# A change to a kernel

A Trainium2 kernel in raw Bass. Each change is traced through the code before it is run; then its result is given, and at the end why.

## The inputs

From the reference program:

~~~python
D_MODEL = 2048
BATCH = 1
SEQ = 256
DEPTH = 2
DEC_BATCH = 8
DEC_SEQ = 1
PAST_LEN = 2048
PAGE_SIZE = 128
MIX_WIDTH = D_MODEL
N_MEM = 256
MEM_HEADS = 4
MEM_HEAD_DIM = 128
MEM_WIDTH = MEM_HEADS * MEM_HEAD_DIM
TOK_WIDTH = MIX_WIDTH - MEM_WIDTH
FOX_HEAD_DIM = 128
FOX_HEADS = TOK_WIDTH // FOX_HEAD_DIM
RWKV_HEAD_DIM = 64
RWKV_HEADS = TOK_WIDTH // RWKV_HEAD_DIM
DECAY_LORA = 96
ICLR_LORA = 96
SHIFT_DIM = 3 * TOK_WIDTH + DECAY_LORA + ICLR_LORA
FOX_IN = 3 * TOK_WIDTH + FOX_HEADS + MEM_WIDTH + MIX_WIDTH
RWKV_IN = SHIFT_DIM + MEM_WIDTH + MIX_WIDTH
FOX_SPLITS = (TOK_WIDTH, 2 * TOK_WIDTH, 3 * TOK_WIDTH, 3 * TOK_WIDTH + FOX_HEADS, 3 * TOK_WIDTH + FOX_HEADS + MEM_WIDTH)
RWKV_SPLITS = (SHIFT_DIM, SHIFT_DIM + MEM_WIDTH)
SHIFT_SPLITS = (TOK_WIDTH, 2 * TOK_WIDTH, 3 * TOK_WIDTH, 3 * TOK_WIDTH + DECAY_LORA)
N_FOX_LAYERS = (DEPTH + 1) // 2
N_RWKV_LAYERS = DEPTH // 2
Q_BLOCK = 128
RMS_EPS = 1e-6
GN_EPS = 64e-5
NEG_INF = -1e30
~~~

The reference program's inputs, by name, type and shape:

~~~text
x_prompt: float32 [1, 256, 2048]
x_sample: float32 [8, 1, 2048]
cache_fox_k: float32 [1, 160, 128, 12, 128]
cache_fox_v: float32 [1, 160, 128, 12, 128]
cache_fox_logf: float32 [1, 160, 128, 12]
cache_mem_k: float32 [2, 8, 256, 4, 128]
cache_mem_v: float32 [2, 8, 256, 4, 128]
state_rwkv_wkv: float32 [1, 8, 24, 64, 64]
state_rwkv_shift: float32 [1, 8, 1, 4800]
page_table: int32 [8, 16]
mem_prompt: float32 [1, 256, 2048]
g_pre: float32 [2, 2048]
g_post: float32 [2, 2048]
g_mem: float32 [2, 2048]
w_mem: float32 [2, 2048, 1024]
w_o: float32 [2, 2048, 2048]
fox_w_in: float32 [1, 2048, 7180]
fox_b_f: float32 [1, 12]
rwkv_w_in: float32 [1, 2048, 7360]
rwkv_mu: float32 [1, 4800]
rwkv_w0: float32 [1, 1536]
rwkv_w_w2: float32 [1, 96, 1536]
rwkv_a0: float32 [1, 1536]
rwkv_w_a2: float32 [1, 96, 1536]
rwkv_k_k: float32 [1, 1536]
rwkv_k_a: float32 [1, 1536]
rwkv_r_k: float32 [1, 1536]
rwkv_ln_w: float32 [1, 1536]
rwkv_ln_b: float32 [1, 1536]
~~~

## The kernel

This version passes the check below. Parts that the changes do not touch are left out, as marked.

~~~python
from contextlib import ExitStack
import numpy as np
import concourse.bass as bass
from concourse import mybir
F32 = mybir.dt.float32
I32 = mybir.dt.int32
ALU = mybir.AluOpType
ACT = mybir.ActivationFunctionType
AX = mybir.AxisListType
P = 128
D = 2048
KT = D // P
NPR = 256
NS = 8
T = NPR + NS
NT = NPR // P
FH = 12
MH = 4
NMEM = 256
PAGES = 16
PAGE_W = FH * 128
RP = 12
LORA = 96
SHT = 38
U = 256
# ... lines 26 to 31 left out
KRING = 4
VRING = 4
AR = 11500
# ... lines 35 to 40 left out
C_ID, C_ONE, C_BO, C_TRI, C_CAUS = 0, 128, 384, 512, 640
# ... lines 42 to 63 left out
M_Q, M_QM0, M_KV, M_G0, M_WO0 = 8, 20, 24, 48, 64
M_LORA, M_QM1, M_RKV, M_G1, M_WO1 = 88, 90, 94, 130, 146
U_MEM = (0, 40)
U_Q, U_QM0, U_KV, U_G0, U_WO0 = 4, 10, 12, 24, 32
U_LORA, U_QM1, U_G1, U_WO1 = 44, 46, 48, 56
def trunk_step(nc, I, O):
    ctx = ExitStack()
    with ctx:
        def sb(name, shape, dt=F32):
            return ctx.enter_context(nc.sbuf_tensor(name, shape, dt))
        sems = {}
        def sem(name):
            if name not in sems:
                sems[name] = ctx.enter_context(nc.semaphore(name))
            return sems[name]
        xT = sb("xT", [P, KT, T])
        hT = sb("hT", [P, KT, T])
        oT = sb("oT", [P, KT, T])
        gT = sb("gT", [P, KT, T])
        wring = sb("wring", [P, 2, KT * U])
# ... lines 84 to 94 left out
        arena = sb("arena", [P, AR])
# ... lines 96 to 98 left out
            def take(self, *shape, parts=P):
                n = int(np.prod(shape))
                a = self.ap[0:parts, self.at:self.at + n]
                self.at += n
                assert self.at <= self.size, (self.at, self.size)
                if len(shape) == 1:
                    return a
                names = "abcd"[:len(shape)]
                return a.rearrange(f"p ({' '.join(names)}) -> p {' '.join(names)}",
                                   **{x: s for x, s in zip(names, shape)})
        psum = ctx.enter_context(nc.psum_tensor("psum", [P, 8, 512], F32))
        A, B, Wp, Y = (psum[:, n, :] for n in (2, 3, 4, 7))
        X = psum[:, 5:7, :]
        gflat = gT[:, :, :].rearrange("p k t -> p (k t)")
        kring = kvr[:, 0:KRING * PAGE_W].rearrange("p (r n) -> p r n", r=KRING)
        vring = kvr[:, KRING * PAGE_W:(KRING + VRING) * PAGE_W].rearrange("p (r n) -> p r n", r=VRING)
        runit = kvr[:, 0:2 * RUNIT].rearrange("p (r n) -> p r n", r=2)
        vunit = kvr[:, 2 * RUNIT:].rearrange("p (r n) -> p r n", r=2)
        ident = cst[:, C_ID:C_ID + P]
        ones = cst[:, C_ONE:C_ONE + P]
        blockones = cst[:, C_BO:C_BO + P]
        r0 = Region(arena, AR)
        qT = r0.take(KT, T)
        kvp = r0.take(4, T)
        lf = r0.take(NS * PAGES * FH)
# ... lines 124 to 138 left out
        rinv = r0.take(2)
        rg = Region(gflat, KT * T)
        qd = rg.take(FH * P)
        qb = rg.take(FH * P)
        Pp = rg.take(2, NPR)
# ... lines 144 to 150 stand in the diff
        dg = r0.take(FH)
        ld = r0.take(FH)
        mb = r0.take(FH)
        pse = r0.take(FH)
        ps = r0.take(FH)
# ... lines 156 to 161 stand in the diff
        pb = r1.take(2, 3, T + 1)
        sx = r1.take(3, T)
        df = r1.take(T)
        lw = r1.take(T)
        aa = r1.take(T)
# ... lines 167 to 179 left out
        s0 = r1.take(2, NS * 64)
# ... lines 181 to 202 left out
        def val(i, per, k):
            return k if i is None else i * per + k
        ahead = ("lv_w", "prepared", "stored_kv", "kv_free", "pair_done", "mix", "rw_out", "gm_out", "pair_stored_p", "y_out")
        def after(n):
            return n + 1
        class Chain:
            def __init__(self, eng, name):
                self.eng, self.s, self.n, self.i, self.per = eng, sem(name), 0, None, 0
            def do(self, ins):
                self.n += 1
                ins.then_inc(self.s, 1)
                self.eng.wait_ge(self.s, val(self.i, self.per, self.n))
            def enter(self, i, per):
                self.i, self.per, self.n0 = i, per, self.n
# ... lines 217 to 222 left out
        def _(sp):
            sp.dma_start(cst[:, :], I["consts"]).then_inc(sem("const_in"), 16)
            sp.dma_start(gflat[:, 0:KT * NMEM], I["memT"].rearrange("p k t -> p (k t)")).then_inc(sem("mem_in0"), 16)
            sp.dma_start(gvec[:, :, :, :].rearrange("p a l k -> p (a l k)"), I["gvec"]).then_inc(sem("vec_in"), 16)
            sp.dma_start(bf[:, :], I["bf"]).then_inc(sem("vec_in2"), 16)
            sp.dma_start(muL[:, :], I["muL"]).then_inc(sem("vec_in3"), 16)
            sp.dma_start(lnv[:, :, :].rearrange("p a b -> p (a b)"), I["lnv"]).then_inc(sem("vec_in5"), 16)
            sp.dma_start(shL[:, :, :], I["shL"]).then_inc(sem("vec_in4"), 16)
            def unit(arr, index, slot):
                dst = wring[:, slot, :]
                if isinstance(index, int):
                    src = arr[index]
                else:
                    src = arr[bass.ds(index, 1)].rearrange("a p n -> (a p) n")
                sp.dma_start(dst[:, 0:src.shape[1]], src).then_inc(sem(f"w_full{slot}"), 16)
            def units(arr, count, m0):
                with sp.Fori(0, count // 2) as i:
                    for j in range(2):
                        index = sp.snap(i * 2 + j)
                        sp.wait_ge(sem("p_done"), val(i, 4, m0 + 2 * j - 2))
# ... lines 243 to 245 left out
            sp.dma_start(xT[:, :, :], I["xT"]).then_inc(sem("x_in"), 16)
            for n in range(2, 4):
                sp.wait_ge(sem("p_done"), 2 * n - 2)
# ... lines 249 to 255 left out
            sp.wait_ge(sem("p_done"), M_MEM[1] + 8 - 2)
            unit(I["wl"], 0, 0)
            sp.wait_ge(sem("p_done"), M_MEM[1] + 8)
            unit(I["wl"], 1, 1)
            sp.wait_ge(sem("p_done"), M_LORA + 1)
            unit(I["wqm1"], 0, 0)
            sp.wait_ge(sem("p_done"), M_LORA + 2)
            unit(I["wqm1"], 1, 1)
# ... lines 264 to 276 stand in the diff
                    sp.wait_ge(sem("p_done"), val(i, 6, M_RKV + 3 * j + 3))
                    pair(a, "wrkv", runit[:, j, :], f"r_full{j}")
                    sp.wait_ge(sem("prepared"), after(val(i, 2, j + 1)))
                    pair(b, "vrkv", vunit[:, j, :], f"v1_full{j}")
                    sp.wait_ge(sem(f"pair_stored{j}"), val(i, 16, 16))
                    pair(c, "s0", s0[:, j, :], f"s0_full{j}")
            sp.wait_ge(sem("pair_done"), after(RP))
# ... lines 284 to 286 left out
        def _(pool):
            pool.dma_start(pts[:, :], I["pt"].rearrange("(a b) -> a b", a=1)).then_inc(sem("pt_in"), 16)
# ... lines 289 to 292 left out
            def k_page(s, g, nth):
# ... lines 294 to 296 left out
                pool.dma_start(kring[:, g % KRING, :],
                               I["ck"][bass.ds(pid, 1)].rearrange("a p n -> (a p) n")).then_inc(sem(f"k_full{g % KRING}"), 16)
                pool.dma_start(lf[:, bass.ds((s * PAGES + g) * FH, FH)],
                               I["cf"][bass.ds(pid, 1)].rearrange("a p n -> (a p) n")).then_inc(sem(f"k_full{g % KRING}"), 16)
            def v_page(s, g, nth):
                if nth is not None:
                    pool.wait_ge(sem("v_used"), nth)
                pid = page_id(s, g)
                pool.dma_start(vring[:, g % VRING, :],
                               I["cv"][bass.ds(pid, 1)].rearrange("a p n -> (a p) n")).then_inc(sem(f"v_full{g % VRING}"), 16)
# ... lines 307 to 311 left out
            with pool.Fori(1, NS - 1) as s:
                for g in range(PAGES):
                    v_page(s, g, s * PAGES + (g - VRING + 1))
                    k_page(s + 1, g, s * PAGES + (PAGES + g - KRING + 1))
            for g in range(PAGES):
# ... lines 317 to 326 stand in the diff
                        pool.wait_ge(sem("ms_free"), val(i, 2, layer * NS + j + 1))
                        for ring, name, full in ((kring, "cmk", "mk_full"), (vring, "cmv", "mv_full")):
# ... lines 329 to 334 stand in the diff
                    o = i * 2 + j
                    for n in range(LEVELS):
                        if n == 0:
                            pool.wait_ge(sem("gm_out"), after(o * 4 + 4))
                        if n == 2:
                            pool.wait_ge(sem("tu_out"), o * LEVELS + 1)
# ... lines 341 to 346 stand in the diff
            def project(i, base_u, m0, rhs, n, width=P, tiles=2, srcs=None):
                for j in range(2):
                    pe.wait_ge(sem(f"w_full{j}"), val(i, 16, 16 * (base_u // 2 + 1)))
                    w = wring[:, j, 0:KT * tiles * width].rearrange("p (k n) -> p k n", k=KT)
                    for t in range(tiles):
                        m = m0 + j * tiles + t
                        pe.wait_ge(sem("p_free"), val(i, 2 * tiles, m + 1))
                        for k in range(KT):
                            last = mm(psum[0:width, m % 2, 0:n], w[:, k, t * width:(t + 1) * width], rhs[:, k, 0:n],
                                      start=(k == 0), stop=(k == KT - 1))
                        last.then_inc(sem("p_done"), 1)
# ... lines 358 to 363 left out
            def memory(layer):
# ... lines 365 to 369 left out
                for h in range(MH):
                    pe.wait_ge(sem("mv_t"), layer * MH + h + 1)
                    pe.wait_ge(sem("mr_out"), layer * MH + h)
# ... lines 373 to 375 left out
            def attend_prompt(h, o, keys, queries, values, causal):
# ... lines 377 to 387 left out
                last.then_inc(sem("at_s"), 1)
# ... lines 389 to 398 left out
                pe.wait_ge(sem("at_o"), o)
                if causal:
                    mm(Y[:, 0:P], values[:, 0, :], PT[:, 0, 0:P], start=True, stop=True)
                q0 = P if causal else 0
                mm(Y[:, q0:NPR], values[:, 0, :], PT[:, 0, q0:NPR], start=True, stop=False)
# ... lines 404 to 413 stand in the diff
                    mm(A[:, 0:n], cst[:, C_TRI:C_TRI + P], lf[:, bass.ds(s * n, n)], start=True, stop=False)
                    mm(A[:, 0:n], ones, Fs, start=False, stop=False)
                    mm(A[:, 0:n].rearrange("p (g h) -> p g h", h=FH), cst[0:FH, C_ONE:C_ONE + P],
# ... lines 417 to 444 stand in the diff
            pe.wait_ge(sem("n_out"), 2)
            with pe.Fori(0, 3) as i:
                project(i, U_Q, M_Q, hT, T)
            project(None, U_QM0, M_QM0, hT, T)
# ... lines 449 to 461 left out
                pe.wait_ge(sem("at_in"), h + 1)
                attend_prompt(h, h, kmT[:, h, :], qh[:, 0, :], vmr[:, :, h, :], False)
            with pe.Fori(0, FH // 2) as i:
# ... lines 465 to 473 left out
                for j in range(2):
                    pe.wait_ge(sem("at_in"), val(i, 2, MH + j + 1))
                    o = i * 2 + (MH + j)
                    attend_prompt(None, o, kvp[:, j, 0:NPR], qh[:, j, 0:NPR], vrow[:, j, :, :], True)
            pe.wait_ge(sem("self_p"), 1)
# ... lines 479 to 487 stand in the diff
                spread_queries("fs", FH, s, 1, 0)
# ... lines 489 to 497 stand in the diff
            sum_squares(2, hT, T)
            memory(1)
            sum_squares(4, hT, T)
            pe.wait_ge(sem("n_out"), 5)
            project(None, U_LORA, M_LORA, hT, T, width=LORA, tiles=1)
            project(None, U_QM1, M_QM1, hT, T)
            for h in range(MH):
# ... lines 505 to 511 stand in the diff
                w = runit[:, b, :].rearrange("p (k n) -> p k n", k=KT)
                def project_part(n):
                    if not fill:
                        return
# ... lines 516 to 518 left out
                    if n % 4 == 0:
                        pe.wait_ge(sem("p_free"), val(i, 6, m + 1))
# ... lines 521 to 523 left out
                    if n % 4 == 3:
                        last.then_inc(sem("p_done"), 1)
                def lora():
# ... lines 527 to 529 left out
                    pe.wait_ge(sem("prepared"), after(at(1, 1)))
# ... lines 531 to 550 left out
                def products(q):
# ... lines 552 to 555 left out
                    pe.wait_ge(sem("rw_out"), after(at(2, 4)))
                    if q >= 2:
                        pe.wait_ge(sem("gm_out"), after(at(4, 4 + q - 1)))
# ... lines 559 to 611 left out
                def outputs(c):
# ... lines 613 to 615 left out
                    pe.wait_ge(sem("y_out"), after(at(2, c)))
# ... lines 617 to 624 left out
                    mm(Y[:, P:2 * P], rows[:, b, c, P:2 * P], v, start=False, stop=True).then_inc(sem("y_y"), 1)
                def group_norm(n):
                    if solve:
                        pe.wait_ge(sem("gn_in"), at(2, n + 1))
                        mm(Y[:, 0:T], blockones, (yT, gdf)[n], start=True, stop=True).then_inc(sem("gn_y"), 1)
# ... lines 630 to 659 left out
            pe.wait_ge(sem("lr_out"), 1)
            pair_step(None, -2, False, False, True)
            pair_step(None, -1, False, True, True)
            with pe.Fori(0, RP // 2 - 1) as i:
                for j in range(2):
# ... lines 665 to 672 stand in the diff
            sum_squares(5, hT, T)
        @block.scalar
        def _(act):
            ac = nc.scalar.activation
            ch = Chain(act, "act_step")
            act.dma_start(wfb, I["wf"]).then_inc(sem("wf_in"), 16)
            act.sem_inc(sem("p_free"), 2)
            def tile_out(i, per, m, dst, n, func=ACT.Copy, scale=1.0, width=P, then=None):
                act.wait_ge(sem("p_done"), val(i, per, m + 1))
                ac(dst, psum[0:width, m % 2, 0:n], func, scale=scale).then_inc(sem("p_free"), 1)
            def dyn(buf, i, k):
                return buf[:, bass.ds(i + k, 1), :].rearrange("p a t -> p (a t)")
            def root(o, buf):
                act.wait_ge(sem("n_ms"), o + 1)
                ac(buf, buf, ACT.Sqrt).then_inc(sem("n_rt"), 1)
            def memory(layer):
                root((0, 3)[layer], rs[:, 0:NMEM])
                for m in range(8):
                    dst = kmT[:, m, :] if m < 4 else kvp[:, m - 4, 0:NMEM]
                    act.wait_ge(sem("p_done"), M_MEM[layer] + m + 1)
                    if m >= 4:
                        ac(dst, psum[:, m % 2, 0:NMEM], ACT.Copy).then_inc(sem("mv_t"), 1)
                        act.wait_ge(sem("mv_t"), layer * MH + m - 3)
                        act.sem_inc(sem("p_free"), 1)
                    else:
                        ac(dst, psum[:, m % 2, 0:NMEM], ACT.Copy).then_inc(sem("p_free"), 1)
                act.wait_ge(sem("p_free"), M_MEM[layer] + 8 + 2)
                act.dma_start(O["mk"][layer], kmT[:, :, :].rearrange("p h t -> p (h t)")).then_inc(sem("stored_mem"), 16)
                act.dma_start(O["mv"][layer].rearrange("p (h t) -> p h t", h=MH), kvp[:, :, 0:NMEM]).then_inc(sem("stored_mem"), 16)
                for h in range(MH):
                    act.wait_ge(sem("mr_t"), layer * MH + h + 1)
                    ac(vmr[:, :, h, :], B[:, 0:NPR].rearrange("p (t n) -> p t n", t=NT), ACT.Copy).then_inc(sem("mr_out"), 1)
                act.wait_ge(sem("stored_mem"), 32 * (layer + 1))
            def attend_prompt(o, causal, dst):
# ... lines 707 to 712 left out
                act.wait_ge(sem("at_y"), o)
                if causal:
                    ac(PT[:, 0, :], B[:, 0:NPR], ACT.Copy)
                    ac(PT[:, 1, P:NPR], B[:, NPR + P:2 * NPR], ACT.Copy).then_inc(sem("at_pt"), 1)
                else:
# ... lines 718 to 723 stand in the diff
                    act.wait_ge(sem("ms_free"), val(i, per, o + 2))
# ... lines 725 to 740 stand in the diff
                for t in range(4):
                    tile_out(i, 4, M_Q + t, dyn(qT, i * 4, t), T, scale=SCALE)
            for t in range(4):
                tile_out(None, 4, M_QM0 + t, qT[:, FH + t, :], T, scale=SCALE)
            act.wait_ge(sem("f_abs"), 1)
            ch.do(ac(ftmp, ftmp, ACT.Exp, scale=-1.0))
            ac(ftmp, ftmp, ACT.Ln, bias=1.0).then_inc(sem("f_ln"), 1)
            act.wait_ge(sem("f_out"), 1)
            act.dma_start(O["lf"], fpT).then_inc(sem("stored_lf"), 16)
            act.wait_ge(sem("f_t"), 1)
            ac(frow.rearrange("p t h -> p (t h)"), B[:, 0:NT * FH], ACT.Copy).then_inc(sem("f_row"), 1)
            act.wait_ge(sem("d_y"), 1)
            ac(dT, A[0:FH, 0:NPR], ACT.Copy).then_inc(sem("d_out"), 1)
            for h in range(MH):
                attend_prompt(h, False, oT[:, FH + h, 0:NPR])
            with act.Fori(0, FH // 2) as i:
                act.wait_ge(sem("stored_kv"), after(val(i, 32, 0)))
                act.wait_ge(sem("kv_free"), after(val(i, 1, 0)))
                for t in range(4):
                    act.wait_ge(sem("p_done"), val(i, 4, M_KV + t + 1))
                    ac(kvp[:, t, :], psum[:, t % 2, 0:T], ACT.Copy)
                    ac((kS, vS)[t // 2][:, bass.ds(i * 2 + t % 2, 1), :].rearrange("p a t -> p (a t)"),
                       psum[:, t % 2, NPR:T], ACT.Copy).then_inc(sem("p_free"), 1)
                act.wait_ge(sem("p_free"), val(i, 4, M_KV + 4 + 2))
                act.sem_inc(sem("kv_out"), 1)
                for n, name in enumerate(("fk", "fv")):
                    act.dma_start(O[name][:, bass.ds(i * (2 * T), 2 * T)],
                                  kvp[:, 2 * n:2 * n + 2, :].rearrange("p a t -> p (a t)")).then_inc(sem("stored_kv"), 16)
                act.wait_ge(sem("vr_t"), val(i, 1, 1))
                act.wait_ge(sem("at_y"), val(i, 2, MH))
                ac(vrow, B.rearrange("p (h t n) -> p h t n", h=2, t=NT), ACT.Copy).then_inc(sem("vr_out"), 1)
                for j in range(2):
                    attend_prompt(i * 2 + (MH + j), True, oT[:, bass.ds(i * 2 + j, 1), 0:NPR].rearrange("p a t -> p (a t)"))
# ... lines 774 to 783 stand in the diff
                    tile_out(i, 4, M_WO0 + t, dyn(oT, i * 4, t), T)
            root(2, rs)
            act.wait_ge(sem("stored_kv"), after(32 * FH // 2))
            memory(1)
            root(4, rs)
            act.wait_ge(sem("lr_free"), 1)
            for t in range(2):
                tile_out(None, 2, M_LORA + t, pb[0:LORA, 0, t, 1:T + 1], T, width=LORA)
            act.wait_ge(sem("lr_s"), 1)
            ac(wlT[0:LORA, 0, :], sx[0:LORA, 0, :], ACT.Tanh)
            ac(wlT[0:LORA, 1, :], sx[0:LORA, 1, :], ACT.Copy).then_inc(sem("lr_out"), 1)
            for t in range(4):
# ... lines 796 to 802 stand in the diff
                vec = lambda n: vunit[:, a, OFF_V + n:OFF_V + n + 1]
                def projected(t):
                    if fill:
                        if t == 0 and j != -2:
                            act.wait_ge(sem("mix"), after(at(1, 1)))
                        tile_out(i, 6, M_RKV + 6 + 3 * j + t, pb[:, b, t, 1:T + 1], T)
                def level(n):
                    if solve:
                        act.wait_ge(sem("lv_w"), after(at(LEVELS, n + 1)))
                        ac(Wsb, Wp, ACT.Copy).then_inc(sem("ws_out"), 1)
                def chain(c):
                    if solve:
# ... lines 815 to 817 left out
                        ac(two(Cn), own(Wp[:, 0:384]), ACT.Copy, scale=-1.0).then_inc(sem("c_out"), 1)
                        act.wait_ge(sem("sa_y"), at(2, c + 1))
                        ac(SA[:, 0:64], Wp[:, 256:320], ACT.Copy)
                        ac(SA[:, 64:P], Wp[:, 448:512], ACT.Copy).then_inc(sem("sa_out"), 1)
                if prepare:
                    act.wait_ge(sem("wa_y"), at(1, 2))
                    ac(lw, A[:, 0:T], ACT.Sigmoid, bias=vec(W0))
                    ac(aa, B[:, 0:T], ACT.Sigmoid, bias=vec(A0)).then_inc(sem("wa_out"), 1)
                level(1)
                level(2)
                if prepare:
                    act.wait_ge(sem("kk_ss"), at(1, 2))
                    ac(kk, A[:, 0:T], ACT.Sqrt).then_inc(sem("kk_rt"), 1)
                projected(0)
                level(3)
                if prepare:
# ... lines 834 to 838 left out
                    ac(lw[:, NPR:T], lw[:, NPR:T], ACT.Exp).then_inc(sem("ex_out"), 1)
# ... lines 840 to 842 left out
                if prepare:
                    for c in range(NT):
                        act.wait_ge(sem("rw_t"), at(2, 2 + c + 1))
                        ac(rows[:, a, c, :], (A, B)[c][:, 0:3 * P], ACT.Copy).then_inc(sem("rw_out"), 1)
# ... lines 847 to 850 left out
                if prepare:
                    act.wait_ge(sem("ss_out"), at(1, 2))
                    act.dma_start(O["ws"][bass.ds(i * 2 + (j + 1), 1)].rearrange("a p n -> (a p) n") if i is not None else O["ws"][j + 1],
                                  s0[:, a, :]).then_inc(sem(f"pair_stored{a}"), 16)
                if solve:
                    act.wait_ge(sem("gn_ms"), at(1, 1))
                    ac(grn, grn, ACT.Sqrt).then_inc(sem("gn_rt"), 1)
# ... lines 858 to 862 left out
            with act.Fori(0, RP // 2 - 1) as i:
                for j in range(2):
                    pair_step(i, j, True, True, True)
            pair_step(None, RP - 2, True, True, False)
            pair_step(None, RP - 1, True, False, False)
# ... lines 868 to 876 stand in the diff
                    tile_out(i, 4, M_WO1 + t, dyn(oT, i * 4, t), T)
            root(5, rs)
            act.wait_ge(sem("x_out"), 2)
            act.dma_start(O["yT"], xT[:, :, :].rearrange("p k t -> p (k t)")).then_inc(sem("stored_y"), 16)
            act.wait_ge(sem("stored_y"), 16)
            act.wait_ge(sem("stored_lf"), 16)
            act.wait_ge(sem("stored_sh"), 16)
            act.wait_ge(sem("stored_kv"), after(32 * FH // 2))
            for j in range(2):
                act.wait_ge(sem(f"pair_stored{j}"), 16 * RP // 2)
            act.wait_ge(sem("pair_stored_p"), after(16 * RP))
        @block.vector
        def _(dve):
            v_ = nc.vector
# ... lines 891 to 896 left out
            def inverse_root(o, n):
                dve.wait_ge(sem("n_ss"), o + 1)
                ts(rs[:, 0:n], A[:, 0:n], 1.0 / D, RMS_EPS, ALU.mult, ALU.add).then_inc(sem("n_ms"), 1)
# ... lines 900 to 909 left out
                dve.wait_ge(sem("at_s"), o + 1)
# ... lines 911 to 919 left out
                last.then_inc(sem("at_p"), 1)
            def memory_prompt(base, q):
                for h in range(MH):
                    dve.wait_ge(sem("at_s"), base + h)
                    v_.tensor_copy(qh[:, 0, 0:NPR], q[:, h, 0:NPR]).then_inc(sem("at_in"), 1)
# ... lines 925 to 937 stand in the diff
                    elif g == ng - 1:
                        last.then_inc(sem("ms_kd"), 1)
            def softmax(x, s, nh, ng, i, per, o):
                g3 = lambda b: b[:, 0:ng * nh].rearrange("p (g h) -> p g h", h=nh)
# ... lines 942 to 951 stand in the diff
                    ch.do(tt(S, S, A[:, 0:ng * nh], ALU.add))
                else:
                    dve.wait_ge(sem("ms_kd"), val(i, per, o + 1))
                v_.tensor_reduce(mx[:, 0:nh], S[:, 0:ng * nh].rearrange("p (g h) -> p h g", h=nh), AX.X, ALU.max)\
                    .then_inc(sem(x + "_mx"), 1)
                dve.wait_ge(sem(x + "_mt"), val(i, per, o + 1))
                ch.do(v_.tensor_reduce(m12[0:nh, :], B[0:nh, 0:P], AX.X, ALU.max))
                ts(dg[0:nh, 0:nh], ident[0:nh, 0:nh], m12[0:nh, 0:1], None, ALU.mult).then_inc(sem(x + "_dg"), 1)
                dve.wait_ge(sem(x + "_mb"), val(i, per, o + 1))
# ... lines 961 to 966 left out
                if fox:
                    dve.wait_ge(sem(x + "_dg"), val(i, per, o + 1))
                tt(g3(S), g3(S), bc(mb), ALU.subtract).then_inc(sem(x + "_sub"), 1)
                dve.wait_ge(sem(x + "_e"), val(i, per, o + 1))
                v_.tensor_reduce(ps[:, 0:nh], Ps[:, 0:ng * nh].rearrange("p (g h) -> p h g", h=nh), AX.X, ALU.add)\
                    .then_inc(sem(x + "_ps"), 1)
                dve.wait_ge(sem(x + "_den"), val(i, per, o + 1))
                if fox:
                    ch.do(tt(rden[:, 0:nh], A[:, 256:256 + nh], pse[:, 0:nh], ALU.add))
                    ch.do(v_.reciprocal(rden[:, 0:nh], rden[:, 0:nh]))
                    ch.do(tt(osum, vS[:, :, bass.ds(s, 1)].rearrange("p h a -> p (h a)"), pse, ALU.mult))
                else:
# ... lines 979 to 986 stand in the diff
                    tt(out, Y[:, 0:nh].unsqueeze(2), rden[:, 0:nh].unsqueeze(2), ALU.mult).then_inc(sem("ms_free"), 1)
            def memory_samples(layer, q):
                with dve.Fori(0, NS // 2) as i:
                    ch.enter(i, 2 * 3)
                    for j in range(2):
                        s = i * 2 + (NPR + j)
                        score("ms", MH, 2, q[:, :, bass.ds(s, 1)],
                              lambda g: dve.wait_ge(sem(f"mk_full{j}"), val(i, 16, 16 * (layer * NS // 2 + 1))),
                              lambda g, h: kring[:, j, g * 512 + h * P:g * 512 + (h + 1) * P], i, 2, layer * NS + j)
                        softmax("ms", None, MH, 2, i, 2, layer * NS + j)
                        finish("ms", None, MH, oT[:, FH:KT, bass.ds(s, 1)], i, 2, layer * NS + j)
                    ch.leave(NS // 2)
            def gated(n, samples):
                dve.wait_ge(sem("ms_free"), samples + 2)
                dve.wait_ge(sem("p_free"), n)
# ... lines 1002 to 1004 left out
            def residual(o, n, layer):
                dve.wait_ge(sem("p_free"), n)
# ... lines 1007 to 1019 left out
            dve.sem_inc(sem("ms_free"), 2)
# ... lines 1021 to 1034 left out
            dve.wait_ge(sem("p_free"), M_QM0 + 4 + 2)
# ... lines 1036 to 1041 left out
                dve.wait_ge(sem("at_s"), val(i, 2, MH))
                v_.tensor_copy(qh[:, :, 0:NPR], qT[:, bass.ds(i * 2, 2), 0:NPR])
                for j in range(2):
                    dve.wait_ge(sem("at_s"), val(i, 2, MH + j))
                    sel = ident[0:FH, bass.ds(i * 2 + j, 1)]
                    ts(dm[:, 0, :], dT, sel, None, ALU.mult)
                    ts(dm[:, 1, :], dT, sel, -1.0, ALU.mult, ALU.mult).then_inc(sem("at_in"), 1)
                    attend_prompt(i * 2 + (MH + j), True)
                dve.wait_ge(sem("at_s"), val(i, 2, MH + 2))
                dve.wait_ge(sem("at_in"), val(i, 2, MH + 2))
                dve.sem_inc(sem("kv_free"), 1)
                ch.leave(FH // 2)
            dve.wait_ge(sem("p_free"), M_KV + 24 + 2)
            dve.wait_ge(sem("at_o"), MH + FH)
            tt(prod[:, 0:FH * NS].rearrange("p (h s) -> p h s", h=FH), qT[:, 0:FH, NPR:T], kS, ALU.mult).then_inc(sem("self_p"), 1)
            dve.wait_ge(sem("self_y"), 1)
            v_.tensor_copy(selfS.rearrange("p h s -> p (h s)"), A[:, 0:FH * NS]).then_inc(sem("self_out"), 1)
            dve.wait_ge(sem("self_out"), 1)
            def column(buf, s):
                return buf[:, 0:FH, NPR + s:NPR + s + 1] if isinstance(s, int) else buf[:, 0:FH, bass.ds(s + NPR, 1)]
            def pages(s, i):
# ... lines 1063 to 1077 stand in the diff
            dve.wait_ge(sem("mem_in1"), 16)
            norm(3, oT, memv, NMEM, gmem(1))
            norm(4, hT, xT, T, gpre(1))
            for n in range(3, 5):
                dve.wait_ge(sem(f"vec_in{n}"), 16)
# ... lines 1083 to 1091 left out
            dve.wait_ge(sem("p_free"), M_LORA + 2 + 2)
            v_.memset(shout[:, SHT - 2:SHT, :], 0.0)
            for x in range(2):
                last = shift(x, LORA, pb[:, 0, x, :], shL[0:LORA, x, :], muL[0:LORA, x:x + 1], shout[0:LORA, SHT - 2 + x, :])
            last.then_inc(sem("lr_s"), 1)
            dve.wait_ge(sem("lr_out"), 1)
            dve.wait_ge(sem("p_free"), M_QM1 + 4 + 2)
# ... lines 1099 to 1105 stand in the diff
                b, a = j % 2, (j + 1) % 2
                o = i * 2 + j if i is not None else j
                col = lambda n: vunit[:, a, OFF_V + n:OFF_V + n + 1]
                r, k, v = (sx[:, x, :] for x in range(3))
                bo = bonus[:, a, :]
# ... lines 1111 to 1115 left out
                def first():
# ... lines 1117 to 1121 left out
                    dve.wait_ge(sem("lv_w"), after(at(LEVELS, 1)))
                    tt(TU[:, :, 0:P], idb, Wp.rearrange("p (q t) -> p q t", q=4), ALU.subtract).then_inc(sem("tu_out"), 1)
                def level(n):
                    if solve:
                        dve.wait_ge(sem("lv_d"), at(LEVELS - 1, n))
                        tt(TU, TU, X.rearrange("p b (q n) -> p (b q) n", q=2), ALU.subtract).then_inc(sem("tu_out"), 1)
                def mix():
                    for name in ("v1_full", "s0_full"):
                        dve.wait_ge(sem(f"{name}{a}"), val(i, 16, 16 * ((j + 1) // 2 + 1)))
                    dve.wait_ge(sem("p_free"), val(i, 6, M_RKV + 3 * j + 6 + 2))
# ... lines 1132 to 1136 left out
                def keys():
                    dve.wait_ge(sem("mix"), after(at(1, 2)))
# ... lines 1139 to 1200 left out
                if solve:
                    dve.wait_ge(sem("y_y"), at(2, 1))
                    v_.tensor_copy(yT[:, 0:P], Y[:, 0:P])
                    dve.wait_ge(sem("pair_stored_p"), after(at(16, 0)))
# ... lines 1205 to 1208 left out
                if prepare:
# ... lines 1210 to 1217 left out
                    tt(s3, s3, zt, ALU.add).then_inc(sem("ss_out"), 1)
# ... lines 1219 to 1234 left out
                if solve:
# ... lines 1236 to 1248 left out
                    dve.sem_inc(sem("pair_done"), 1)
            ch.do(v_.memset(pb[:, :, :, 0:1], 0.0))
            dve.wait_ge(sem("masks_in"), 16)
            pair_step(None, -1, False, True)
            with dve.Fori(0, RP // 2 - 1) as i:
                ch.enter(i, STEPS)
                for j in range(2):
                    pair_step(i, j, True, True)
# ... lines 1257 to 1262 stand in the diff
         "lf": (FH, T), "sh": (P, SHT * 9), "wp": (RP, P, P), "ws": (RP, P, NS * 64)}
def kernel(**inputs):
    import concourse.bacc as bacc
    from concourse.bass_utils import run_bass_kernel_spmd as run
    x = {k: np.asarray(v) for k, v in inputs.items()}
# ... lines 1268 to 1277 left out
    A_["memT"] = tiles(x["mem_prompt"][0].T)
# ... lines 1279 to 1320 left out
    arrays, I, O = {}, {}, {}
    for n, a in A_.items():
        a = np.ascontiguousarray(a)
        arrays["in_" + n] = a
        I[n] = nc.dram_tensor("in_" + n, a.shape, mybir.dt.from_np(a.dtype), kind="ExternalInput").ap()
    for n, shape in _OUTS.items():
        O[n] = nc.dram_tensor("out_" + n, shape, F32, kind="ExternalOutput").ap()
# ... lines 1328 to 1332 left out
    fox = [o[n].reshape(P, FH, T).transpose(2, 1, 0) for n in ("fk", "fv")]
    lf = o["lf"].T
# ... lines 1335 to 1345 left out
~~~

## The check

Each version is built for the chip and then run in the instruction-level simulator with its race detector on. The run must end, and the outputs must be finite and agree with the reference within bounds. A version can fail by a data race, a semaphore race, a deadlock, NaN or inf, wrong values, a read of memory that it has not written, or a refusal by the build. The simulator fills memory that was never written with NaN and refuses most reads of bytes that still belong to an earlier tile.

## Change 1, to the kernel above

~~~diff
--- before.py
+++ after.py
@@ -144,7 +144,7 @@
         PT = rg.take(2, NPR)
         r0.at = base0
         S = r0.take(PAGES * FH)
-        Ps = r0.take(PAGES * FH)
+        Ps = r0.take(PAGES * FH + 32)
         Fs = r0.take(PAGES * FH)
         mx = r0.take(FH)
         m12 = r0.take(1)
@@ -156,6 +156,8 @@
         rden = r0.take(FH)
         osum = r0.take(FH)
         prod = r0.take(P)
+        Osb = r0.take(4 * P, parts=96)
+        mqd, mqb = (kvp.rearrange("p a t -> p (a t)")[:, n * MH * P:(n + 1) * MH * P] for n in range(2))
         r1 = Region(arena, AR)
         qT1 = r1.take(MH, T)
         wlT = r1.take(2, T)
@@ -264,13 +266,15 @@
             def pair(index, name, dst, full):
                 src = I[name][index] if isinstance(index, int) else I[name][bass.ds(index, 1)].rearrange("a p n -> (a p) n")
                 sp.dma_start(dst, src).then_inc(sem(full), 16)
-            sp.wait_ge(sem("ms_free"), 2 * NS + 2)
+            sp.wait_ge(sem("ms_free"), NS + 2)
             for j in range(2):
                 pair(j, "wrkv", runit[:, j, :], f"r_full{j}")
                 pair(j, "vrkv", vunit[:, j, :], f"v1_full{j}")
-                pair(j, "s0", s0[:, j, :], f"s0_full{j}")
             sp.wait_ge(sem("p_done"), M_QM1 + 4)
             sp.dma_start(masks, I["masks"]).then_inc(sem("masks_in"), 16)
+            sp.wait_ge(sem("at_o"), 2 * MH + FH)
+            for j in range(2):
+                pair(j, "s0", s0[:, j, :], f"s0_full{j}")
             with sp.Fori(0, RP // 2 - 1) as i:
                 for j in range(2):
                     a, b, c = sp.snap(i * 2 + (2 + j)), sp.snap(i * 2 + (2 + j)), sp.snap(i * 2 + (2 + j))
@@ -317,10 +321,7 @@
                 v_page(NS - 1, g, (NS - 1) * PAGES + g - VRING + 1)
             pool.wait_ge(sem("k_used"), NS * PAGES)
             pool.wait_ge(sem("v_used"), NS * PAGES)
-            for layer in range(2):
-                if layer == 1:
-                    pool.wait_ge(sem("p_done"), M_WO0 + 16)
-                    pool.dma_start(gflat[:, 0:KT * NMEM], I["memT"].rearrange("p k t -> p (k t)")).then_inc(sem("mem_in1"), 16)
+            def cached_memory(layer):
                 with pool.Fori(0, NS // 2) as i:
                     for j in range(2):
                         row = i * 2 + (layer * NS + j)
@@ -329,6 +330,9 @@
                             pool.dma_start(ring[:, j, 0:1024].rearrange("p (t n) -> p t n", t=2),
                                            I[name][bass.ds(row, 1)].rearrange("a (t p) n -> p (a t) n", p=P))\
                                 .then_inc(sem(f"{full}{j}"), 16)
+            cached_memory(0)
+            pool.wait_ge(sem("p_done"), M_WO0 + 16)
+            pool.dma_start(gflat[:, 0:KT * NMEM], I["memT"].rearrange("p k t -> p (k t)")).then_inc(sem("mem_in1"), 16)
             pool.wait_ge(sem("masks_in"), 16)
             with pool.Fori(0, RP // 2) as i:
                 for j in range(2):
@@ -341,6 +345,8 @@
                         pool.wait_ge(sem("lv_w"), after(o * LEVELS + max(n - 1, 0)))
                         lm = masks[:, K_LM + n * P:K_LM + (n + 1) * P].unsqueeze(1).to_broadcast([P, 4, P])
                         nc.gpsimd.tensor_tensor(NM[:, n % 2, :, :], GM[:, j, :, 0:P], lm, ALU.mult).then_inc(sem("nm_out"), 1)
+            pool.wait_ge(sem("pair_done"), after(RP))
+            cached_memory(1)
         @block.tensor
         def _(pe):
             mm = nc.tensor.matmul
@@ -404,10 +410,11 @@
                 mm(Y[:, q0:NPR], values[:, 1, :], PT[:, 1, q0:NPR], start=False, stop=True).then_inc(sem("at_y"), 1)
             def spread_queries(x, nh, i, per, o):
                 pe.wait_ge(sem(x + "_qd"), val(i, per, o + 1))
+                src = qd if x == "fs" else mqd
                 for c in range(nh // 4):
-                    last = mm((Wp, X[:, 0, :], X[:, 1, :])[c], ones, qd[:, c * 512:(c + 1) * 512], start=True, stop=True)
+                    last = mm((Wp, X[:, 0, :], X[:, 1, :])[c], ones, src[:, c * 512:(c + 1) * 512], start=True, stop=True)
                 last.then_inc(sem(x + "_qb"), 1)
-            def softmax_sample(s, x, nh, fox, i, per, o):
+            def softmax_sample(s, x, nh, fox, i, per, o, between=lambda: None):
                 if fox:
                     pe.wait_ge(sem(x + "_ld"), val(i, per, o + 1))
                     n = PAGES * FH
@@ -417,28 +424,45 @@
                        ld[0:FH, :].unsqueeze(1).to_broadcast([FH, PAGES, FH]), start=False, stop=True).then_inc(sem(x + "_b"), 1)
                 pe.wait_ge(sem(x + "_mx"), val(i, per, o + 1))
                 nc.tensor.transpose(B[0:nh, 0:P], mx[:, 0:nh], ident).then_inc(sem(x + "_mt"), 1)
+                between()
                 pe.wait_ge(sem(x + "_dg"), val(i, per, o + 1))
                 mm(A[:, 256:256 + nh], cst[0:nh, C_ONE:C_ONE + P], dg[0:nh, 0:nh], start=True, stop=True).then_inc(sem(x + "_mb"), 1)
+                between()
+                between()
                 pe.wait_ge(sem(x + "_ps"), val(i, per, o + 1))
                 mm(A[:, 256:256 + nh], ones, ps[:, 0:nh], start=True, stop=True).then_inc(sem(x + "_den"), 1)
-            def weigh_values(nh, ng, fox, full, slots):
-                for g in range(ng):
-                    full(g)
-                    for h in range(nh):
-                        last = mm(Y[:, h:h + 1], slots(g, h), Ps[:, g * nh + h:g * nh + h + 1],
-                                  start=(g == 0 and h == 0), stop=(g == ng - 1), skip_group_check=True)
-                    if fox:
-                        last.then_inc(sem("v_used"), 1)
-                if not fox:
-                    last.then_inc(sem("ms_pv"), 1)
-            def memory_samples(layer):
+            def gates_and_samples(layer, base_u, m0):
                 with pe.Fori(0, NS // 2) as i:
                     for j in range(2):
-                        spread_queries("ms", MH, i, 2, layer * NS + j)
-                        softmax_sample(None, "ms", MH, False, i, 2, layer * NS + j)
-                        weigh_values(MH, 2, False,
-                                     lambda g: pe.wait_ge(sem(f"mv_full{j}"), val(i, 16, 16 * (layer * NS // 2 + 1))),
-                                     lambda g, h: vring[:, j, g * 512 + h * P:g * 512 + (h + 1) * P])
+                        o, parts = layer * NS + j, [0]
+                        w = wring[:, j, :].rearrange("p (k n) -> p k n", k=KT)
+                        def between():
+                            n = parts[0]
+                            parts[0] += 1
+                            t, m = n // 4, m0 + 2 * j + n // 4
+                            if n == 0:
+                                pe.wait_ge(sem(f"w_full{j}"), val(i, 16, 16 * (base_u // 2 + 1)))
+                            if n % 4 == 0:
+                                pe.wait_ge(sem("p_free"), val(i, 4, m + 1))
+                            for k in range(4 * (n % 4), 4 * (n % 4) + 4):
+                                last = mm(psum[:, m % 2, 0:T], w[:, k, t * P:(t + 1) * P], hT[:, k, :],
+                                          start=(k == 0), stop=(k == KT - 1))
+                            if n % 4 == 3:
+                                last.then_inc(sem("p_done"), 1)
+                        spread_queries("ms", MH, i, 2, o)
+                        for _ in range(3):
+                            between()
+                        softmax_sample(None, "ms", MH, False, i, 2, o, between)
+                        between()
+                        pe.wait_ge(sem(f"mv_full{j}"), val(i, 16, 16 * (layer * NS // 2 + 1)))
+                        for g in range(2):
+                            for h in range(MH):
+                                last = mm(Y[:, h:h + 1], vring[:, j, g * 512 + h * P:g * 512 + (h + 1) * P],
+                                          Ps[:, g * MH + h:g * MH + h + 1],
+                                          start=(g == 0 and h == 0), stop=(g == 1), skip_group_check=True)
+                        last.then_inc(sem("ms_pv"), 1)
+                        between()
+                        assert parts[0] == 8
             pe.wait_ge(sem("const_in"), 16)
             memory(0)
             sum_squares(1, hT, T)
@@ -479,9 +503,16 @@
             mm(A[:, 0:FH * NS], ones, prod[:, 0:FH * NS], start=True, stop=True).then_inc(sem("self_y"), 1)
             pe.wait_ge(sem("self_out"), 1)
             def page_values(s):
-                weigh_values(FH, PAGES, True,
-                             lambda g: pe.wait_ge(sem(f"v_full{g % VRING}"), s * (16 * PAGES // VRING) + 16 * (g // VRING + 1)),
-                             lambda g, h: vring[:, g % VRING, h * P:(h + 1) * P])
+                for g in range(PAGES):
+                    pe.wait_ge(sem(f"v_full{g % VRING}"), s * (16 * PAGES // VRING) + 16 * (g // VRING + 1))
+                    for c in range(FH // 4):
+                        last = mm(Y[32 * c:32 * c + 32, :], Ps[:, g * FH + 4 * c:g * FH + 4 * c + 32],
+                                  vring[:, g % VRING, c * 512:(c + 1) * 512], start=(g == 0), stop=(g == PAGES - 1))
+                    last.then_inc(sem("v_used"), 1)
+                pe.wait_ge(sem("o_sb"), s + 1)
+                for c in range(4):
+                    last = nc.tensor.transpose(Wp[:, c * 96:(c + 1) * 96], Osb[:, c * P:(c + 1) * P], ident[0:96, 0:96])
+                last.then_inc(sem("o_t"), 1)
             spread_queries("fs", FH, None, 1, 0)
             softmax_sample(0, "fs", FH, True, None, 1, 0)
             with pe.Fori(1, NS) as s:
@@ -489,9 +520,7 @@
                 page_values(s - 1)
                 softmax_sample(s, "fs", FH, True, s, 1, 0)
             page_values(NS - 1)
-            memory_samples(0)
-            with pe.Fori(0, 4) as i:
-                project(i, U_G0, M_G0, hT, T)
+            gates_and_samples(0, U_G0, M_G0)
             pe.wait_ge(sem("u_out"), 1)
             with pe.Fori(0, 4) as i:
                 project(i, U_WO0, M_WO0, gT, T)
@@ -505,7 +534,6 @@
                 o = MH + FH + h
                 pe.wait_ge(sem("at_in"), o + 1)
                 attend_prompt(h, o, kmT[:, h, :], qh[:, 0, :], vmr[:, :, h, :], False)
-            memory_samples(1)
             def pair_step(i, j, solve, prepare, fill):
                 at = lambda per, k: val(i, 2 * per, per * j + k)
                 b, a = j % 2, (j + 1) % 2
@@ -665,8 +693,7 @@
                     pair_step(i, j, True, True, True)
             pair_step(None, RP - 2, True, True, False)
             pair_step(None, RP - 1, True, False, False)
-            with pe.Fori(0, 4) as i:
-                project(i, U_G1, M_G1, hT, T)
+            gates_and_samples(1, U_G1, M_G1)
             pe.wait_ge(sem("u_out"), 2)
             with pe.Fori(0, 4) as i:
                 project(i, U_WO1, M_WO1, gT, T)
@@ -718,6 +745,9 @@
                     ac(PT[:, :, :].rearrange("p a t -> p (a t)"), B[:, :], ACT.Copy).then_inc(sem("at_pt"), 1)
                 act.wait_ge(sem("at_y"), o + 1)
                 ac(dst, Y[:, 0:NPR], ACT.Copy).then_inc(sem("at_o"), 1)
+            def values_out(s):
+                act.wait_ge(sem("v_used"), s * PAGES + PAGES)
+                ac(Osb, Y[0:96, :], ACT.Copy).then_inc(sem("o_sb"), 1)
             def attend_sample(x, nh, ng, i, per, o):
                 act.wait_ge(sem(x + "_qb"), val(i, per, o + 1))
                 if x == "ms":
@@ -725,16 +755,20 @@
                 else:
                     act.wait_ge(sem("k_used"), val(i, PAGES, PAGES * o))
                 for c in range(nh // 4):
-                    last = ac(qb[:, c * 512:(c + 1) * 512], (Wp, X[:, 0, :], X[:, 1, :])[c], ACT.Copy)
+                    last = ac((qb if x == "fs" else mqb)[:, c * 512:(c + 1) * 512], (Wp, X[:, 0, :], X[:, 1, :])[c], ACT.Copy)
                 last.then_inc(sem(x + "_qbs"), 1)
+                if x == "fs" and i is not None:
+                    values_out(i - 1)
                 act.wait_ge(sem(x + "_sub"), val(i, per, o + 1))
                 if x == "fs":
                     ac(pse, pse, ACT.Exp)
                 ac(Ps[:, 0:nh * ng], S[:, 0:nh * ng], ACT.Exp).then_inc(sem(x + "_e"), 1)
-            def memory_samples(layer):
+            def gates_and_samples(layer, m0):
                 with act.Fori(0, NS // 2) as i:
                     for j in range(2):
                         attend_sample("ms", MH, 2, i, 2, layer * NS + j)
+                        for t in range(2):
+                            tile_out(i, 4, m0 + 2 * j + t, dyn(gT, i * 4, 2 * j + t), T, func=ACT.Silu)
             memory(0)
             root(1, rs)
             with act.Fori(0, 3) as i:
@@ -774,10 +808,8 @@
             attend_sample("fs", FH, PAGES, None, 1, 0)
             with act.Fori(1, NS) as s:
                 attend_sample("fs", FH, PAGES, s, 1, 0)
-            memory_samples(0)
-            with act.Fori(0, 4) as i:
-                for t in range(4):
-                    tile_out(i, 4, M_G0 + t, dyn(gT, i * 4, t), T, func=ACT.Silu)
+            values_out(NS - 1)
+            gates_and_samples(0, M_G0)
             act.wait_ge(sem("u_out"), 1)
             with act.Fori(0, 4) as i:
                 for t in range(4):
@@ -796,7 +828,6 @@
                 tile_out(None, 4, M_QM1 + t, qT1[:, t, :], T, scale=SCALE)
             for h in range(MH):
                 attend_prompt(MH + FH + h, False, oT[:, FH + h, 0:NPR])
-            memory_samples(1)
             def pair_step(i, j, solve, prepare, fill):
                 at = lambda per, k: val(i, 2 * per, per * j + k)
                 b, a = j % 2, (j + 1) % 2
@@ -868,9 +899,7 @@
             act.wait_ge(sem("mix"), after(RP))
             act.dma_start(O["sh"], shout[:, :, :].rearrange("p a b -> p (a b)")).then_inc(sem("stored_sh"), 16)
             act.wait_ge(sem("pair_done"), after(RP))
-            with act.Fori(0, 4) as i:
-                for t in range(4):
-                    tile_out(i, 4, M_G1 + t, dyn(gT, i * 4, t), T, func=ACT.Silu)
+            gates_and_samples(1, M_G1)
             act.wait_ge(sem("u_out"), 2)
             with act.Fori(0, 4) as i:
                 for t in range(4):
@@ -925,13 +954,14 @@
                     attend_prompt(base + h, False)
             def score(x, nh, ng, q, full, page, i, per, o):
                 fox = x == "fs"
-                tt(qd[:, 0:nh * P].rearrange("p (h n) -> p h n", h=nh), ident.unsqueeze(1).to_broadcast([P, nh, P]),
+                q_d, q_b = (qd, qb) if fox else (mqd, mqb)
+                tt(q_d[:, 0:nh * P].rearrange("p (h n) -> p h n", h=nh), ident.unsqueeze(1).to_broadcast([P, nh, P]),
                    q.to_broadcast([P, nh, P]), ALU.mult).then_inc(sem(x + "_qd"), 1)
                 dve.wait_ge(sem(x + "_qbs"), val(i, per, o + 1))
                 for g in range(ng):
                     full(g)
                     for h in range(nh):
-                        last = v_.tensor_tensor_reduce(page(g, h), page(g, h), qb[:, h * P:(h + 1) * P], 1.0, 0.0,
+                        last = v_.tensor_tensor_reduce(page(g, h), page(g, h), q_b[:, h * P:(h + 1) * P], 1.0, 0.0,
                                                        ALU.mult, ALU.add, S[:, g * nh + h:g * nh + h + 1])
                     if fox:
                         last.then_inc(sem("k_used"), 1)
@@ -942,10 +972,13 @@
                 bc = lambda b: b[:, 0:nh].unsqueeze(1).to_broadcast([P, ng, nh])
                 fox = x == "fs"
                 if fox:
-                    lfs = lambda g: lf[:, bass.ds(s * (PAGES * FH) + g * FH, FH)]
                     ch.do(v_.memset(Fs[:, (PAGES - 1) * FH:PAGES * FH], 0.0))
-                    for g in range(PAGES - 2, -1, -1):
-                        ch.do(tt(Fs[:, g * FH:(g + 1) * FH], Fs[:, (g + 1) * FH:(g + 2) * FH], lfs(g + 1), ALU.add))
+                    ch.do(v_.tensor_copy(Fs[:, 0:(PAGES - 1) * FH], lf[:, bass.ds(s * (PAGES * FH) + FH, (PAGES - 1) * FH)]))
+                    n = 1
+                    while n < PAGES:
+                        m = (PAGES - n) * FH
+                        ch.do(tt(Fs[:, 0:m], Fs[:, 0:m], Fs[:, n * FH:], ALU.add))
+                        n *= 2
                     ts(ld[0:FH, :], ident[0:FH, 0:FH], fpT[:, bass.ds(s + NPR, 1)], None, ALU.mult).then_inc(sem(x + "_ld"), 1)
                     dve.wait_ge(sem(x + "_b"), val(i, per, o + 1))
                     dve.wait_ge(sem("k_used"), s * PAGES + PAGES)
@@ -979,8 +1012,10 @@
                     ch.do(v_.reciprocal(rden[:, 0:nh], A[:, 256:256 + nh]))
             def finish(x, s, nh, out, i, per, o):
                 if x == "fs":
-                    dve.wait_ge(sem("v_used"), s * PAGES + PAGES)
-                    ch.do(tt(osum, osum, Y[:, 0:nh], ALU.add))
+                    dve.wait_ge(sem("o_t"), s + 1)
+                    turned = Wp[:, 0:4 * 97].rearrange("p (b x) -> p b x", x=97)[:, :, 0:96:32]
+                    o3 = osum.rearrange("p (c b) -> p b c", b=4)
+                    ch.do(tt(o3, o3, turned, ALU.add))
                     ch.do(tt(out, osum[:, 0:nh].unsqueeze(2), rden[:, 0:nh].unsqueeze(2), ALU.mult))
                 else:
                     dve.wait_ge(sem("ms_pv"), val(i, per, o + 1))
@@ -1063,15 +1098,17 @@
                 score("fs", FH, PAGES, column(qT, s),
                       lambda g: dve.wait_ge(sem(f"k_full{g % KRING}"), s * (32 * PAGES // KRING) + 32 * (g // KRING + 1)),
                       lambda g, h: kring[:, g % KRING, h * P:(h + 1) * P], i, 1, 0)
+            ch.do(v_.memset(Ps[:, PAGES * FH:], 0.0))
             pages(0, None)
             softmax("fs", 0, FH, PAGES, None, 1, 0)
             with dve.Fori(1, NS) as s:
-                ch.enter(s - 1, 24)
+                ch.enter(s - 1, 14)
                 pages(s, s)
                 finish("fs", s - 1, FH, column(oT, s - 1), s, 1, 0)
                 softmax("fs", s, FH, PAGES, s, 1, 0)
                 ch.leave(NS - 1)
             finish("fs", NS - 1, FH, column(oT, NS - 1), None, 1, 0)
+            dve.wait_ge(sem("stored_kv"), after(32 * FH // 2))
             memory_samples(0, qT[:, FH:KT, :])
             gated(M_G0 + 16 + 2, NS)
             residual(2, M_WO0 + 16 + 2, 0)
@@ -1099,7 +1136,6 @@
             dve.wait_ge(sem("mr_out"), 2 * MH)
             memory_prompt(MH + FH, qT1)
             dve.wait_ge(sem("at_o"), 2 * MH + FH)
-            memory_samples(1, qT1)
             dve.wait_ge(sem("vec_in5"), 16)
             def pair_step(i, j, solve, prepare):
                 at = lambda per, k: val(i, 2 * per, per * j + k)
@@ -1257,6 +1293,7 @@
                 ch.leave(RP // 2 - 1)
             pair_step(None, RP - 2, True, True)
             pair_step(None, RP - 1, True, False)
+            memory_samples(1, qT1)
             gated(M_G1 + 16 + 2, 2 * NS)
             residual(5, M_WO1 + 16 + 2, 1)
 _OUTS = {"yT": (P, KT * T), "mk": (2, P, MH * NMEM), "mv": (2, P, MH * NMEM), "fk": (P, FH * T), "fv": (P, FH * T),
~~~

### Trace

1. The hunks, in order.
- Regions: `Ps` grows to 224 columns. `Osb` is new (96 partitions, 512 columns). `mqd`, `mqb` are views of `kvp`.
- SP: `runit`/`vunit` loads wait `ms_free` NS+2. `s0` loads move behind `at_o` 2·MH+FH.
- Pool: `cached_memory(1)` moves behind `pair_done`.
- PE: `gates_and_samples` weaves gate matmuls (banks 0, 1) into the memory samples. `page_values` writes `Y` in three 32-row blocks, then transposes `Osb` into `Wp`. The layer 1 samples move after the pair steps.
- ACT: `values_out` (`o_sb`), gate tiles per sample.
- DVE: doubling sum in `Fs`, `turned` read in `finish`, tail memset, chain count 14, `stored_kv` wait, moved `memory_samples(1)`.

2. Sizes. `kvp` is 4·264 = 1056 columns per partition; two views of 512 use 1024. The last `Ps` slice starts at 15·12+8 = 188 and ends at 220, within 224. The arena total rests on lines left out; `take` asserts it, and the growth is 544 columns.

3. Are the columns past 192 of `Ps` ever unwritten? `ch.do(v_.memset(Ps[:, PAGES * FH:], 0.0))` runs before `pages(0, None)`, whose `fs_qd` PE awaits. Later exps write only 0:192, so the tail stays zero.

4. Do the new value products give the right numbers? Block c puts weight column g·12+4c+r in row 32c+r, against `vring` columns c·512 onward. Row 32c+b at columns b·128..b·128+127 is thus head 4c+b. Other rows are finite surplus. All 96 rows and 512 columns are written before `Y[0:96, :]` is copied.

5. Can the three open groups in bank 7 clear each other? The Trainium skill's PSUM page makes a start clear the bank over only the quadrants written. Blocks at 0, 32, 64 are separate quadrants, and each starts once at g = 0. The starts are legal column tiles.

6. Transposes: chunk b lands at `Wp` column 96b+row. Wanted address: 96b+32c+b = 97b+32c. `turned` takes x = 97 and `0:96:32`, giving exactly 97b+{0,32,64}; 388 columns fit in 512. `osum` viewed as `p b c` matches h = 4c+b. The add has one PSUM input.

7. `Wp` ordering. In trip s, PE spreads queries s into `Wp`, does page values s-1, and awaits `o_sb` ≥ s. ACT copies `Wp` to `qb` before `values_out(s - 1)`; the ScalarE queue is strict FIFO, and the later copy's increment releases PE. The next spread waits `fs_qd`, which DVE sends after the chained read of `turned`. For the last sample, the memory spread waits `ms_qd`, which follows `finish(NS - 1)`.

8. `Y` and `Osb` reuse. PE's next write of `Y` follows `o_sb`. ACT's next write of `Osb` waits `v_used` s·16+16, raised by matmuls issued after the previous transposes; matmuls complete in program order. ACT writes the next `Ps` only after `values_out`, so after the value matmuls.

9. Does the fox loop deadlock? In trip 1 DVE needs `fs_qbs`, which ACT sends before blocking on `v_used` 16; PE then delivers 16, ACT sends `o_sb`, PE sends `o_t`, and `finish(0)` proceeds. Trip 7 is the same, and `values_out(7)` follows the loop. No cycle.

10. Doubling sum: initially Fs[g] = lf[g+1], Fs[15] = 0. Steps 1, 2, 4, 8 make each entry a window of 16, the full suffix. The reads lead the writes by n·12 columns in one ascending pass, and fp32 `tensor_tensor` has no split-half mode. Page `lf` arrivals are covered by the `k_full` waits in `score`.

11. Chain count. Old: 1+15 for `Fs`, 1 for S, 1 for `m12`, 3 for denominator and `osum`, 2 in `finish`, totalling 23; 24 implies one in the unseen lines. New: 6 for `Fs` instead of 16, so 14. It agrees.

12. Gate weaving. Parts: 3, 1, 2, 1, 1 = 8, matching the assert. Tile m = m0+2j+t, with i·4 added in the waits. First trip m = 48, `p_free` ≥ 49; last i = 3, j = 1, t = 1 gives m = 63, `p_free` ≥ 64. Could PE block ACT? Tile 1 begins between `ms_mb` and `ms_ps`, needing only tile m-2, which ACT emptied after the preceding sample. ACT's wait for `ms_sub` needs `ms_mb`, issued before that. It proceeds.

13. Gate outputs go to `gT` while the samples run. The fox `qd`, `qb` there are dead once `ms_qd` is sent. Memory samples use `mqd`, `mqb`, which is why those moved.

14. `kvp` reuse in layer 0: DVE waits `stored_kv` before writing `mqd`, and ACT's `mqb` follows `ms_qb`. The removed early layer 1 samples carried `ms_free` 2·NS+2 for SP. Now `runit` overwrites rings last read in layer 0 (`ms_free` 10 covers that), and `s0` waits `at_o` 20 = 4+12+4, the end of the prompt attentions. The SP order of masks, then `at_o`, has no producer behind it.

15. Layer 1 samples late: `qT1` is the first 1056 columns of `r1` and nothing printed rewrites it. Rings are refilled only after `pair_done`; `ms_free` o = 8 needs 9, already reached.

16. Do the `r0` buffers now overwrite something still being stored? `mqd`/`mqb` cover 4224 to 5248. In `r1`, `df`, `lw`, `aa` end at 4758; beyond that, takes are left out. The last `wp` store is awaited by ACT only at the end, so an overlap of `S` or `Ps` with the `wp` source would race. Those offsets, and any wait in the left-out lines, are not visible; nothing printed shows an overlap.

17. Weighing: every visible count, address and ordering closes. The riskiest new access is `turned` in `Wp`, closed by `dve.wait_ge(sem("o_t"), s + 1)` and the later `fs_qd`. The remaining doubt is the late layer 1 writes over `r1` while pair stores may be in flight, a possible data race. The forecast is a pass.

Verdict before the run: it passes the check (chance of passing: 70 in 100).

### Result

The version passed the check.

## Why change 1 passed

A near version failed with a data race:

~~~text
RaceCondition: Single-core race (core 0)
WRITE(arena) without proper synchronization with prior op WRITE(arena) that updates s0_full0 to 16, but this WRITE only waited on s0_full0 >= 0. The prior op is SDMA packets on HWDGE queue of SP (qSPDynamicHW) engines 0,1,2,3,4,5,6,7,8,9,10,11,12,13,14,15 (#58 on engine 0).
Prior Instruction I-233 :  SP DMACopy out=[dt.float32@arena_set+8414:[[11500, 128], [1, 512]]] in=[dt.float32@in_s0_set:[[512, 128], [1, 512]]] queue=qSPDynamicHW mode=Copy oob_is_err=True cce_op=AluOpType.bypass single_packet=False ant_dge_precooked=True  update:S[s0_full0]+=16
[cut]
~~~

From that version to this one:

~~~diff
--- before.py
+++ after.py
@@ -271,7 +271,9 @@
                 pair(j, "wrkv", runit[:, j, :], f"r_full{j}")
                 pair(j, "vrkv", vunit[:, j, :], f"v1_full{j}")
-                pair(j, "s0", s0[:, j, :], f"s0_full{j}")
             sp.wait_ge(sem("p_done"), M_QM1 + 4)
             sp.dma_start(masks, I["masks"]).then_inc(sem("masks_in"), 16)
+            sp.wait_ge(sem("at_o"), 2 * MH + FH)
+            for j in range(2):
+                pair(j, "s0", s0[:, j, :], f"s0_full{j}")
             with sp.Fori(0, RP // 2 - 1) as i:
                 for j in range(2):
~~~

The place most likely to break is the `s0` load. `s0` is taken from `r1`, and `r0` and `r1` are both regions of the one `arena`, so scratch written before the pair steps may lie on the same columns. In the kernel before change 1, `sp.wait_ge(sem("ms_free"), 2 * NS + 2)` held all three loads until the layer 1 memory samples were done, and those followed the layer 1 prompt attention. Change 1 moves these samples behind the pair steps and lowers the wait to `NS + 2`. The `wrkv` and `vrkv` loads go to `kvr`, whose rings layer 0 has finished with, so that is enough for them. It is not enough for `s0`.

The near version issued `pair(j, "s0", ...)` right there. Its message names I-233, the DMA from `in_s0_set` to `arena_set+8414`, and a later write to `arena` that had waited only on `s0_full0 >= 0`. The second instruction is cut off; likely it is scratch of the layer 1 memory and prompt attention. The passing version moves the load behind `sp.wait_ge(sem("at_o"), 2 * MH + FH)`, which is 20 = 8 + 12, the last prompt attention. The deciding rule, from the message, is that a write over bytes of a DMA needs an order with it. How the chip behaves here was not run.

The trace in hindsight. Step 14 decided it: it noted that the removed samples carried `ms_free` 2·NS+2 for SP and that `s0` now waits on `at_o` 20. It did not say that a write made after layer 0's samples shares `arena` bytes with `s0`, which is what the near run shows; that this write is attention scratch is inferred, because the second instruction is cut off. Steps 2 and 16 rested on left-out takes, and step 11 on one unseen chain step. The pass settles, for the simulator, the arena size and step 16's doubt about late layer 1 writes over stores still in flight. Step 17 put the main risk on `turned` in `Wp`, not on the `s0` load.

To carry over. When a block is moved later and a DMA's wait counted on it, list every buffer that wait guarded: buffers in another region of the same arena may need a new wait although the ring buffers do not.
